# A change to a kernel

A Trainium2 kernel in raw Bass for eight cores. Each change is traced through the code before it is run; then its result is given, and at the end why.

## The reference

~~~python
import jax, jax.numpy as jnp
from jax import lax
import numpy as np
D_MODEL = 1024
BATCH = 8
SEQ = 8192
DEPTH = 1
DEC_BATCH = 32
DEC_SEQ = 2048
PAST_LEN = 128
MIX_WIDTH = D_MODEL
W_A = MIX_WIDTH // 2
W_B = MIX_WIDTH - W_A
HEAD_DIM = 64
N_HEADS_A = W_A // HEAD_DIM
N_HEADS_B = W_B // HEAD_DIM
CONV_A = 3
CONV_B = 31
RMS_EPS = 1e-6
LN_EPS = 1e-5
IN_COLS = 4 * W_A + 3 * W_B
SPLITS = (W_A, 2 * W_A, 3 * W_A, 4 * W_A, 4 * W_A + W_B, 4 * W_A + 2 * W_B)
kernel_name = "hybrid_gated_conv_conformer_encoder"
def rmsnorm(x, g):
    xf = x.astype(jnp.float32)
    y = xf * lax.rsqrt(jnp.mean(xf * xf, axis=-1, keepdims=True) + RMS_EPS)
    return (y * g.astype(jnp.float32)).astype(x.dtype)
def dwconv(x, w):
    k = w.shape[0]
    pad = k // 2
    return lax.conv_general_dilated(
        x, w[:, None, :].astype(x.dtype), window_strides=(1,), padding=[(pad, pad)],
        dimension_numbers=("NWC", "WIO", "NWC"), feature_group_count=x.shape[-1])
def head_layernorm(x, g, b):
    bsz, L, _ = x.shape
    xf = x.astype(jnp.float32).reshape(bsz, L, N_HEADS_B, HEAD_DIM)
    mu = jnp.mean(xf, axis=-1, keepdims=True)
    var = jnp.mean(jnp.square(xf - mu), axis=-1, keepdims=True)
    y = ((xf - mu) * lax.rsqrt(var + LN_EPS)).reshape(bsz, L, W_B)
    return (y * g.astype(jnp.float32) + b.astype(jnp.float32)).astype(x.dtype)
def mixer_layer(x, c, norm_g, w_ada, b_ada, w_in, conv_a_w, conv_b_w, conv_b_b, ln_g, ln_b, w_out):
    mod = jax.nn.silu(c) @ w_ada + b_ada
    shift, scale, gate = jnp.split(mod, 3, axis=-1)
    h = rmsnorm(x, norm_g) * (1.0 + scale[:, None, :]) + shift[:, None, :]
    p = h @ w_in
    a_in, a_b, a_c, a_z, b_v, b_g, b_z = jnp.split(p, SPLITS, axis=-1)
    y_a = a_b * dwconv(a_c * a_in, conv_a_w) * jax.nn.silu(a_z)
    u = b_v * jax.nn.sigmoid(b_g)
    u = dwconv(u, conv_b_w) + conv_b_b
    y_b = jax.nn.silu(head_layernorm(u, ln_g, ln_b)) * jax.nn.silu(b_z)
    y = jnp.concatenate([y_a, y_b], axis=-1) @ w_out
    return x + gate[:, None, :] * y
def run_trunk(x, c, norm_g, w_ada, b_ada, w_in, conv_a_w, conv_b_w, conv_b_b, ln_g, ln_b, w_out, final_g):
    for l in range(DEPTH):
        x = mixer_layer(x, c, norm_g[l], w_ada[l], b_ada[l], w_in[l], conv_a_w[l],
                        conv_b_w[l], conv_b_b[l], ln_g[l], ln_b[l], w_out[l])
    return rmsnorm(x, final_g)
def setup_inputs(seed: int = 0) -> dict:
    key = jax.random.key(seed)
    ks = jax.random.split(key, 16)
    f32 = jnp.float32
    D = D_MODEL
    x_prompt = jax.random.normal(ks[0], (BATCH, SEQ, D), f32)
    x_sample = jax.random.normal(ks[1], (DEC_BATCH, DEC_SEQ, D), f32)
    c_prompt = jax.random.normal(ks[2], (BATCH, D), f32)
    c_sample = jax.random.normal(ks[3], (DEC_BATCH, D), f32)
    norm_g = 1.0 + 0.02 * jax.random.normal(ks[4], (DEPTH, D), f32)
    w_ada = jax.random.normal(ks[5], (DEPTH, D, 3 * D), f32) * (D ** -0.5)
    b_ada = 0.02 * jax.random.normal(ks[6], (DEPTH, 3 * D), f32)
    w_in = jax.random.normal(ks[7], (DEPTH, D, IN_COLS), f32) * (D ** -0.5)
    conv_a_w = jax.random.normal(ks[8], (DEPTH, CONV_A, W_A), f32) * (CONV_A ** -0.5)
    conv_b_w = jax.random.normal(ks[9], (DEPTH, CONV_B, W_B), f32) * (CONV_B ** -0.5)
    conv_b_b = 0.02 * jax.random.normal(ks[10], (DEPTH, W_B), f32)
    ln_g = 1.0 + 0.02 * jax.random.normal(ks[11], (DEPTH, W_B), f32)
    ln_b = 0.02 * jax.random.normal(ks[12], (DEPTH, W_B), f32)
    w_out = jax.random.normal(ks[13], (DEPTH, MIX_WIDTH, D), f32) * (MIX_WIDTH ** -0.5)
    final_g = 1.0 + 0.02 * jax.random.normal(ks[14], (D,), f32)
    return {"x_prompt": x_prompt, "x_sample": x_sample, "c_prompt": c_prompt, "c_sample": c_sample,
            "norm_g": norm_g, "w_ada": w_ada, "b_ada": b_ada, "w_in": w_in,
            "conv_a_w": conv_a_w, "conv_b_w": conv_b_w, "conv_b_b": conv_b_b,
            "ln_g": ln_g, "ln_b": ln_b, "w_out": w_out, "final_g": final_g}
def reference(x_prompt, x_sample, c_prompt, c_sample, norm_g, w_ada, b_ada, w_in,
              conv_a_w, conv_b_w, conv_b_b, ln_g, ln_b, w_out, final_g):
    y_prompt = run_trunk(x_prompt, c_prompt, norm_g, w_ada, b_ada, w_in, conv_a_w,
                         conv_b_w, conv_b_b, ln_g, ln_b, w_out, final_g)
    y_sample = run_trunk(x_sample, c_sample, norm_g, w_ada, b_ada, w_in, conv_a_w,
                         conv_b_w, conv_b_b, ln_g, ln_b, w_out, final_g)
    return (y_prompt, y_sample)
~~~

## The kernel

This version passes the check below. Parts that the changes do not touch are left out, as marked.

~~~python
import contextlib
import numpy as np
import concourse.bass as bass
import concourse.mybir as mybir
from concourse.bass_utils import run_bass_kernel_spmd
F32 = mybir.dt.float32
BF16 = mybir.dt.bfloat16
AF = mybir.ActivationFunctionType
ALU = mybir.AluOpType
D = 1024
NT = 512
WA_ = 512
# ... lines 13 to 19 left out
PH = 8
MT = 1024
SH = 5
class Tracker:
# ... lines 24 to 39 left out
    def _sem(self, key):
        if key not in self.sems:
            self.nsem += 1
            self.sems[key] = self.stack.enter_context(self.nc.semaphore("sm%d" % self.nsem))
            self.count[key] = 0
        return self.sems[key]
    def _need(self, eng, evs):
        need = {}
        for ev in evs:
            if ev is None:
                continue
            k, v = ev
            if v > need.get(k, 0):
                need[k] = v
        for k, v in need.items():
            if self.waited[eng].get(k, 0) >= v:
                continue
            self.waited[eng][k] = v
            sem = self.sems[k]
            self.streams[eng].append(lambda e, sem=sem, v=v: e.wait_ge(sem, v))
    def _deps(self, eng, reads, writes):
        evs = []
        for b in reads:
            evs.append(self.lastw.get(b))
        for b in writes:
            evs.append(self.lastw.get(b))
# ... lines 66 to 73 left out
    def op(self, eng, fn, reads=(), writes=(), signal=True):
        self._touch(reads, writes)
        self._need(eng, self._deps(eng, reads, writes))
        self.pending[eng].append((tuple(reads), tuple(writes)))
        if signal:
            self.count[eng] += 1
            v = self.count[eng]
            sem = self.sems[eng]
            self.streams[eng].append(lambda e, fn=fn, sem=sem: fn(e).then_inc(sem, 1))
            ev = (eng, v)
            for rs, ws in self.pending[eng]:
                for b in rs:
                    self.readers.setdefault(b, []).append(ev)
                for b in ws:
                    self.lastw[b] = ev
                    self.readers[b] = []
            self.pending[eng] = []
        else:
            self.streams[eng].append(lambda e, fn=fn: fn(e))
    def dma(self, eng, fn, reads=(), writes=(), semkey=None):
        self._touch(reads, writes)
        self._sem(semkey)
        self._need(eng, self._deps(eng, reads, writes))
        self.count[semkey] += 16
        v = self.count[semkey]
        sem = self.sems[semkey]
        self.streams[eng].append(lambda e, fn=fn, sem=sem: fn(e).then_inc(sem, 16))
        ev = (semkey, v)
        for b in reads:
            self.readers.setdefault(b, []).append(ev)
        for b in writes:
            self.lastw[b] = ev
            self.readers[b] = []
        return ev
# ... lines 108 to 117 left out
class Ring:
# ... lines 119 to 121 left out
    def next(self, pin=False):
# ... lines 123 to 126 left out
        if pin:
            self.pinned.add(j)
        return self.bufs[j], (self.name, j)
    def unpin(self, key):
        self.pinned.discard(key[1])
def build_nc(seq_tiles=SEQ_TILES):
    nseq = len(seq_tiles)
    ntiles = sum(seq_tiles)
    nmac = ntiles // 2
    mac_seq, mac_first, mac_last, mac_halo = [], [], [], []
    nb = 0
    for s, n in enumerate(seq_tiles):
        for t in range(n // 2):
            mac_seq.append(s)
            mac_first.append(t == 0)
            mac_last.append(t == n // 2 - 1)
            if t == n // 2 - 1:
                mac_halo.append(None)
            else:
                mac_halo.append(nb)
                nb += 1
    HC = 16 * nb
    nc = bass.Bass("TRN2", target_bir_lowering=False)
    x_d = nc.dram_tensor("x", [ntiles * NT, D], F32, kind="ExternalInput").ap()
    cT_d = nc.dram_tensor("cT", [D, nseq], F32, kind="ExternalInput").ap()
    ng_d = nc.dram_tensor("ngT", [128, 8], F32, kind="ExternalInput").ap()
    wada_d = nc.dram_tensor("w_ada", [D, 3 * D], F32, kind="ExternalInput").ap()
    badaT_d = nc.dram_tensor("b_adaT", [128, 24], F32, kind="ExternalInput").ap()
    bgate_d = nc.dram_tensor("b_gate", [nseq, D], F32, kind="ExternalInput").ap()
    win_d = nc.dram_tensor("w_in", [D, INC], F32, kind="ExternalInput").ap()
# ... lines 157 to 161 left out
    wout_d = nc.dram_tensor("w_out", [D, D], F32, kind="ExternalInput").ap()
    fg_d = nc.dram_tensor("fg", [1, D], F32, kind="ExternalInput").ap()
    y_d = nc.dram_tensor("y", [ntiles * NT, D], F32, kind="ExternalOutput").ap()
    gate_d = nc.dram_tensor("gate_scratch", [nseq, D], F32).ap()
    u_d = nc.dram_tensor("u_scratch", [2, 512, PH, 128], BF16).ap()
    uh_d = nc.dram_tensor("uh_scratch", [512, PH, 2 * max(nb, 1)], BF16).ap()
# ... lines 168 to 170 left out
    with contextlib.ExitStack() as st:
# ... lines 172 to 177 left out
        w_out_sb = sb("w_out_sb", [128, 8, D], BF16)
        WC = Ring("wc", [sb("wc%d" % i, [128, 4 * SH * 128], BF16) for i in range(2)], T)
        V = sb("V", [128, 32, 132], BF16)
        VH = sb("VH", [128, 32, 2 * max(nb, 1)], BF16)
# ... lines 182 to 184 left out
        t1H = sb("t1H", [128, 4, max(nb, 1)], BF16)
        ga = sb("ga", [128, 4, PH, 128], BF16)
        gb = sb("gb", [128, 4, PH, 128], BF16)
        XN = Ring("xn", [sb("xn%d" % i, [128, PH, 128], BF16) for i in range(2)], T)
        BR = Ring("br", [sb("br%d" % i, [128, PH, 128], BF16) for i in range(2)], T)
# ... lines 190 to 203 left out
        fg_bc = sb("fg_bc", [128, D], F32)
        gate_bc = sb("gate_bc", [128, D], F32)
        xs = sb("xs", [128, 4, D + 2], BF16)
# ... lines 207 to 212 left out
        XB = Ring("xb", [sb("xb%d" % i, [128, D + 1], F32) for i in range(6)], T)
# ... lines 214 to 223 left out
        def small_load(t, d, key):
            T.dma("sync", lambda e: e.dma_start(out=t[:], in_=d), writes=[key], semkey=("ld", key))
        small_load(cT_sb, cT_d.rearrange("(k p) s -> p k s", p=128), "cT")
        identf, ifkey = TP.next(pin=True)
# ... lines 228 to 230 left out
        for xb in XB.bufs:
            T.op("vector", lambda e, xb=xb: e.memset(xb[:, D:D + 1], float(np.sqrt(RMS_EPS * D))), writes=["xeps"])
# ... lines 233 to 240 left out
        def load_w(blk, kh, after=()):
            c = slice(blk * NT, (blk + 1) * NT)
            k0 = kh * 4
            T.dma("gpsimd", lambda e: e.dma_start(out=w_in_sb[:, k0:k0 + 4, c],
                                                  in_=win_d[k0 * 128:(k0 + 4) * 128, c].rearrange("(k p) c -> p k c", p=128)),
                  reads=list(after), writes=[("w_in", blk, kh)], semkey=("wl", blk, kh))
        wo_st = {}
        def wo_load(n):
            kc, c = divmod(n, 4)
            w, wkey = wo_st[n] = WS.next(pin=True)
            T.dma("sync", lambda e: e.dma_start(out=w[:], in_=wout_d[kc * 128:(kc + 1) * 128, c * 256:(c + 1) * 256]),
                  writes=[wkey], semkey=("ws", wkey[1]))
        def wo_mul(n, eng="gpsimd"):
            kc, c = divmod(n, 4)
            w, wkey = wo_st.pop(n)
            T.op(eng, lambda e: e.tensor_tensor(out=w_out_sb[:, kc, c * 256:(c + 1) * 256], in0=w[:], in1=gate_bc[:, c * 256:(c + 1) * 256], op=ALU.mult),
                 reads=[wkey, "gate_bc"], writes=[("w_out", kc, c)])
            WS.unpin(wkey)
        def wo_step(n):
            wo_mul(n)
            if n + 3 < 32:
                wo_load(n + 3)
        a_bufs = {}
        def a_load(i, subs=range(4), after=()):
            m, q = divmod(i, 2)
            for sub in subs:
                xbuf, xkey = XB.next(pin=True)
                T.dma("sync", lambda e, xbuf=xbuf, r=4 * q + sub: e.dma_start(out=xbuf[:, 0:D], in_=x_v[m, r]),
                      reads=list(after), writes=[xkey], semkey=("xl", xkey[1]))
                a_bufs[sub] = (xbuf, xkey)
# ... lines 271 to 278 left out
        def a_scale(xbuf, xkey, dst, dkey, c, np_=128, eng="scalar"):
            if eng == "scalar":
                T.op("scalar", lambda e: e.activation(out=dst[0:np_], in_=xbuf[0:np_, 0:D], func=AF.Copy, scale=rsA[0:np_, c:c + 1]),
                     reads=[xkey, ("rsA", c)], writes=[dkey])
            else:
                T.op("gpsimd", lambda e: e.tensor_scalar(out=dst[0:np_], in0=xbuf[0:np_, 0:D], scalar1=rsA[0:np_, c:c + 1], scalar2=1.0,
                                                         op0=ALU.mult, op1=ALU.mult),
                     reads=[xkey, ("rsA", c)], writes=[dkey])
            XB.unpin(xkey)
# ... lines 288 to 290 left out
        def xbar(i, sub):
            hT = hTb[i % 2]
            T.dma("sync", lambda e: e.dma_start_transpose(out=hT[:, :, sub * 128:(sub + 1) * 128], in_=xs[:, sub, 0:D]),
                  reads=[("xs", sub)], writes=[("hTs", i % 2, sub)], semkey=("xt", i % 2, sub))
        def h_mod(i, kc, eng="scalar"):
            hT, s = hTb[i % 2], mac_seq[i // 2]
            r, w = [("hTs", i % 2, sub) for sub in range(4)] + ["gsT", "shT"], [("hT", i % 2, kc)]
            if eng == "scalar":
                T.op("scalar", lambda e: e.activation(out=hT[:, kc, :], in_=hT[:, kc, :], func=AF.Identity, scale=gsT[:, kc, s:s + 1],
                                                      bias=shT[:, kc, s:s + 1]), reads=r, writes=w)
            else:
                T.op("vector", lambda e: e.tensor_scalar(out=hT[:, kc, :], in0=hT[:, kc, :], scalar1=gsT[:, kc, s:s + 1],
                                                         scalar2=shT[:, kc, s:s + 1], op0=ALU.mult, op1=ALU.add), reads=r, writes=w)
        def turn_tile(i):
            hT, s = hTb[i % 2], mac_seq[i // 2]
            for kc in range(8):
                pb, pkey = PB.next()
                pt = pb[:].bitcast(BF16)
                for sub in range(4):
                    pe_transpose(xs[:, sub, kc * 128:(kc + 1) * 128], ("xs", sub), 128, pt, pkey, sub * 128, sub == 3)
# ... lines 311 to 320 stand in the diff
            xbuf, xkey = a_bufs[sub]
            c = a_square(xbuf, [xkey], xs[:, sub, 0:D + 1], ("xs", sub))
            a_scale(xbuf, xkey, xs[:, sub, 0:D], ("xs", sub), c, eng="gpsimd")
        order = [(blk, kh) for blk in (5, 4, 0, 2, 3, 1, 6) for kh in range(2)]
        mbank, mbkey = PB.next(pin=True)
        for kc in range(8):
            for third in (1, 0):
                xbuf, xkey = mod_load(kc, third)
                for h in range(2):
                    q = (1 - third) * 2 + h
                    T.op("tensor", lambda e, xbuf=xbuf, kc=kc, h=h, q=q: e.matmul(
                        mbank[32 * q:32 * q + 32, :], lhsT=scT[:, kc, :], rhs=xbuf[:, h * NT:(h + 1) * NT],
                        start=(kc == 0), stop=(kc == 7), tile_position=(0, 32 * q)),
                        reads=["scT", xkey], writes=[mbkey], signal=(h == 1))
                if (kc, third) == (5, 1):
                    for n, (blk, kh) in enumerate(order):
                        load_w(blk, kh, after=[xkey] if n == 0 else [])
# ... lines 338 to 343 left out
            if kc >= 4:
                for k2 in (2 * kc - 8, 2 * kc - 7):
                    pb, pkey = PB.next()
                    pt = pb[:].bitcast(BF16)
                    for sub in range(4):
                        pe_transpose(xs[:, sub, k2 * 128:(k2 + 1) * 128], ("xs", sub), 128, pt, pkey, sub * 128, sub == 3)
                    T.op("scalar", lambda e, pt=pt, k2=k2: e.activation(out=hTb[0][:, k2, :], in_=pt[:, 0:NT], func=AF.Copy),
                         reads=[pkey], writes=[("hT", 0, k2)])
        mbuf, mkey = TP.next(pin=True)
        T.op("vector", lambda e: e.tensor_copy(out=mbuf[:], in_=mbank[:]), reads=[mbkey], writes=[mkey])
        PB.unpin(mbkey)
# ... lines 355 to 359 left out
        for third, dst, dkey in ((1, gsT, "gsT"), (0, shT, "shT")):
            bias = badaT[:, third * 8:third * 8 + 8].rearrange("p (h b) -> p h b", h=2).unsqueeze(3).to_broadcast([128, 2, 4, nseq])
            T.op("vector", lambda e, third=third, dst=dst, bias=bias: e.tensor_tensor(
                out=dst[:].rearrange("p (h b) s -> p h b s", h=2), in0=mt5[:, 1 - third, :, :, 0:nseq], in1=bias, op=ALU.add),
                reads=[mtkey, "badaT"], writes=[dkey])
            if third == 1:
                T.op("vector", lambda e: e.tensor_tensor(out=gsT[:], in0=gsT[:], in1=ngT[:].unsqueeze(2).to_broadcast([128, 8, nseq]), op=ALU.mult),
                     reads=["gsT", "ngT"], writes=["gsT"])
        TP.unpin(mkey)
        TP.unpin(ifkey)
        for kc in range(8):
# ... lines 371 to 375 left out
        a_load(1, after=[("w_in", 5, 1)])
        T.dma("sync", lambda e: e.dma_start(out=wtap, in_=wt_d), writes=gbkeys, semkey=("ld", "wtap"))
# ... lines 378 to 381 left out
        def halo_load():
            for c0 in range(0, nb, 8):
                xbuf, xkey = XB.next(pin=True)
                nrow = 16 * min(8, nb - c0)
                xn, xnkey = XN.next(pin=True)
                bs = [(m, b) for m, b in enumerate(mac_halo) if b is not None and c0 <= b < c0 + 8]
                for m, b in bs:
                    T.dma("sync", lambda e, xbuf=xbuf, b=b, c0=c0, m=m: e.dma_start(
                        out=xbuf[16 * (b - c0):16 * (b - c0) + 16, 0:D], in_=x_d[(m + 1) * MT:(m + 1) * MT + 16, :]),
                        writes=[(xkey, b)] + ([xkey] if b == c0 else []), semkey=("hl", b))
                hal.append((c0, nrow, xbuf, xkey, xn[:].rearrange("p r c -> p (r c)"), xnkey, [xkey] + [(xkey, b) for m, b in bs]))
        def halo_scale():
            for c0, nrow, xbuf, xkey, xnf, xnkey, keys in hal:
                jb, jkey = TP.next()
                c = a_square(xbuf, keys, TPT[jkey[1]][:].bitcast(BF16)[:, 0:D + 1], jkey, nrow)
                a_scale(xbuf, xkey, xnf, xnkey, c, np_=nrow)
        def halo_turn():
            for k2 in range(8):
                pb, pkey = PB.next()
                pt = pb[:].bitcast(BF16)
                for n, (c0, nrow, xbuf, xkey, xnf, xnkey, keys) in enumerate(hal):
                    pe_transpose(xnf[0:nrow, k2 * 128:(k2 + 1) * 128], xnkey, nrow, pt, pkey, 16 * c0, n == len(hal) - 1)
                T.op("scalar", lambda e, pt=pt, k2=k2: e.activation(out=hTh(k2), in_=pt[:, 0:HC], func=AF.Copy),
                     reads=[pkey], writes=[("hh", k2)] + Vkeys)
            for c0, nrow, xbuf, xkey, xnf, xnkey, keys in hal:
                XN.unpin(xnkey)
            segs = {}
            for m, b in enumerate(mac_halo):
                if b is not None:
                    lo, hi = segs.get(mac_seq[m], (16 * b, 16 * b))
                    segs[mac_seq[m]] = (min(lo, 16 * b), max(hi, 16 * b + 16))
            hkeys = [("hh", kc) for kc in range(8)]
            for mt_, op in ((gsT, ALU.mult), (shT, ALU.add)):
                for s, (lo, hi) in segs.items():
                    hv = t1[:, :, 1, 0:3, :].rearrange("p j r n -> p j (r n)").rearrange("p j (k c) -> p j k c", k=2)[:, :, :, lo:hi]
                    T.op("gpsimd", lambda e, mt_=mt_, op=op, s=s, lo=lo, hi=hi, hv=hv: e.tensor_tensor(
                        out=hv, in0=hv, in1=mt_[:, :, s:s + 1].rearrange("p (j k) s -> p j k s", j=4).to_broadcast([128, 4, 2, hi - lo]), op=op),
# ... lines 419 to 428 stand in the diff
            T.dma("sync", lambda e: e.dma_start(out=wc_d[h], in_=w), reads=keys, writes=[("wcd", h)], semkey=("wcs", h))
        wc_slot = {}
        def wc_load(h):
            w, wkey = WC.next(pin=True)
# ... lines 433 to 440 stand in the diff
                gate_st["bias"] = TP.next(pin=True)
                bb, bk = gate_st["bias"]
                for q in range(4):
                    T.dma("sync", lambda e, q=q: e.dma_start(out=bb[32 * q:32 * q + nseq, 0:256], in_=bgate_d[:, q * 256:(q + 1) * 256]),
                          writes=[(bk, q)] + ([bk] if q == 0 else []), semkey=("gb", q))
            bank, bkey = gate_st["bank"]
            xbuf, xkey = gate_st[kc]
            for q in range(4):
                T.op("tensor", lambda e, q=q: e.matmul(
                    bank[32 * q:32 * q + 32, 0:256], lhsT=scT[:, kc, :], rhs=xbuf[:, q * 256:(q + 1) * 256],
                    start=(kc == 0), stop=(kc == 7), tile_position=(0, 32 * q)),
                    reads=["scT", xkey], writes=[bkey], signal=(q == 3))
            XB.unpin(xkey)
            if kc == 7:
                bb, bk = gate_st["bias"]
                for q in range(4):
# ... lines 457 to 459 left out
                    T.dma("sync", lambda e, q=q: e.dma_start(out=gate_d[:, q * 256:(q + 1) * 256], in_=bb[32 * q:32 * q + nseq, 0:256]),
                          reads=[bk, (bk, q)], writes=[("gate_d", q)], semkey=("st_gate", q))
                TP.unpin(bk)
                PB.unpin(bkey)
        def load_gate(s):
            T.dma("sync", lambda e: e.dma_start(out=gate_bc[:], in_=gate_d[s:s + 1, :].partition_broadcast(128)),
                  reads=[("gate_d", q) for q in range(4)], writes=["gate_bc"], semkey="ld_gate")
        def mm1(i, col0, n=NT):
            bank, bkey = PB.next()
            blk = col0 // NT
            if i is None:
                for kc in range(8):
                    T.op("tensor", lambda e, bank=bank, kc=kc: e.matmul(bank[:, 0:n], lhsT=w_in_sb[:, kc, col0:col0 + 128], rhs=hTh(kc),
                                                                        start=(kc == 0), stop=(kc == 7)),
                         reads=[("w_in", blk, kc // 4), ("hh", kc)] + Vkeys, writes=[bkey], signal=(kc == 7))
                return bank, bkey
            hT = hTb[i % 2]
            for kc in range(8):
                T.op("tensor", lambda e, bank=bank, kc=kc: e.matmul(bank[:, 0:n], lhsT=w_in_sb[:, kc, col0:col0 + 128], rhs=hT[:, kc, 0:n],
                                                                    start=(kc == 0), stop=(kc == 7)),
                     reads=[("w_in", blk, kc // 4), ("hT", i % 2, kc)] + ([("hTs", i % 2, sub) for sub in range(4)] if kc == 7 else []),
# ... lines 481 to 493 left out
        def gated_rows(grp, m, q, j):
            if m == nmac - 1 and q == 1:
                return hTb[0][:, 4 * grp + j, :], ("hT", 0, 4 * grp + j)
            return (gb if grp else ga)[:, j, 4 * q:4 * q + 4, :].rearrange("p r n -> p (r n)"), ("gb" if grp else "ga", j, q)
# ... lines 498 to 501 left out
        KIND = {"glu": (5, 4, AF.Tanh, 0.5), "a1": (0, 2, AF.Copy, 1.0), "a2": (3, 1, AF.Silu, 1.0)}
        def second(kind, i, j, t, tkey, bank, bkey):
            if kind == "glu":
                u_mul(j, t, tkey, bank, bkey)
            elif kind == "a1":
# ... lines 507 to 510 left out
        def pair_half(kind, i, j, h):
            ba, bb_, func, scale = KIND[kind]
            bank, bkey = mm1(i, (bb_ if h else ba) * NT + j * 128)
            if h == 0:
                t, tkey = half[kind] = TP.next(pin=True)
                act_to(t, tkey, bank, bkey, func, scale)
            else:
                t, tkey = half.pop(kind)
                second(kind, i, j, t, tkey, bank, bkey)
                TP.unpin(tkey)
        def pair(kind, i, j):
            pair_half(kind, i, j, 0)
            pair_half(kind, i, j, 1)
        def pair_all(kind, i, mid=None):
            ba, bb_, func, scale = KIND[kind]
            held = []
            for j in range(4):
                bank, bkey = mm1(i, ba * NT + j * 128)
                t, tkey = TP.next(pin=True)
                act_to(t, tkey, bank, bkey, func, scale)
                held.append((t, tkey))
            if mid is not None:
                mid()
            for j in range(4):
# ... lines 535 to 537 left out
                TP.unpin(tkey)
        def halo_pairs(kind):
            ba, bb_, func, scale = KIND[kind]
            for j in range(4):
# ... lines 542 to 545 left out
                if kind == "glu":
                    uh, uhkey = halo_u
# ... lines 548 to 551 left out
                    T.dma("sync", lambda e, j=j: e.dma_start(out=uh_d[j * 128:(j + 1) * 128],
                                                             in_=uh[:, j * HC:(j + 1) * HC].rearrange("p (s n) -> p s n", s=PH)),
                          reads=[uhkey, (uhkey, j)], writes=[("uhd", j)], semkey=("uh", j))
# ... lines 555 to 559 left out
        def halo_back():
            for j in range(4):
                T.dma("sync", lambda e, j=j: e.dma_start(out=VH[:, 8 * j:8 * j + 8, :],
                                                         in_=uh_d[j * 128:(j + 1) * 128].rearrange("(g c) s n -> (c s) g n", c=16)),
                      reads=[("uhd", j)], writes=[("VH", j)], semkey=("vh", j))
        def u_store(i, j):
            m, q = divmod(i, 2)
            T.dma("sync", lambda e: e.dma_start(out=u_d[m % 2, j * 128:(j + 1) * 128, 4 * q:4 * q + 4, :],
                                                in_=u_sb[:, j, :].rearrange("p (s n) -> p s n", s=4)),
                  reads=[("u", j)], writes=[("ud", m % 2, q, j)], semkey=("us", q, j))
        def v_left(m):
            if mac_first[m]:
                T.op("gpsimd", lambda e: e.memset(V[:, :, 0:2], 0.0), writes=["Vl"])
            else:
                T.op("gpsimd", lambda e: e.tensor_copy(out=V[:, :, 0:2], in_=V[:, :, 128:130]), reads=[("V", j) for j in range(4)], writes=["Vl"])
        def v_right(m):
            b = mac_halo[m]
            if b is None:
                T.op("gpsimd", lambda e: e.memset(V[:, :, 130:132], 0.0), writes=["Vr"])
            else:
                T.op("gpsimd", lambda e: e.tensor_copy(out=V[:, :, 130:132], in_=VH[:, :, 2 * b:2 * b + 2]), reads=[("VH", j) for j in range(4)], writes=["Vr"])
        def v_load(m, j):
            T.dma("sync", lambda e: e.dma_start(out=V[:, 8 * j:8 * j + 8, 2:130],
                                                in_=u_d[m % 2, j * 128:(j + 1) * 128].rearrange("(g c) s n -> (c s) g n", c=16)),
                  reads=[("ud", m % 2, 0, j), ("ud", m % 2, 1, j)], writes=[("V", j)], semkey=("vl", j))
# ... lines 585 to 587 left out
        def tick():
            for st_ in list(lnq):
# ... lines 590 to 595 left out
        def conv(m, h):
            j = h // 2
            bank, bkey = PB.next(pin=True)
            w, wkey = wc_slot.pop(h)
            for g in range(4):
                for k in range(SH):
                    T.op("tensor", lambda e, g=g, k=k: e.matmul(
                        bank[:, g * 128:(g + 1) * 128], lhsT=V[:, 4 * h + g, k:k + 128], rhs=w[:, (g * SH + k) * 128:(g * SH + k + 1) * 128],
                        start=(k == 0), stop=(k == SH - 1)),
                        reads=[wkey, ("V", j), "Vl", "Vr"], writes=[bkey], signal=(g == 3 and k == SH - 1))
            WC.unpin(wkey)
            ob = []
            ls, lskey = LS.next(pin=True)
# ... lines 609 to 617 left out
            def evac():
                if spare(TP) < 2:
                    return False
                ob.extend(TP.next(pin=True))
# ... lines 622 to 624 left out
                PB.unpin(bkey)
# ... lines 626 to 630 left out
            def square():
                sqb.extend(SQ.next(pin=True))
                T.op("scalar", lambda e: e.activation(out=sqb[0][:], in_=ob[0], func=AF.Square, scale=0.125), reads=[ob[1]], writes=[sqb[1]])
            def var():
                T.op("vector", lambda e: e.reduce_sum(out=ls[:, 2, :], in_=sqb[0][:].rearrange("p (r c) -> p r c", r=PH), axis=mybir.AxisListType.X),
                     reads=[sqb[1], lskey], writes=[lskey])
                SQ.unpin(sqb[1])
            def scale():
                if h % 2 == 0:
                    if spare(XN) < 1:
                        return False
                    xb_.extend(XN.next(pin=True))
# ... lines 643 to 649 left out
                TP.unpin(ob[1])
                LS.unpin(lskey)
            steps = [evac, lambda: (mean(), centre()) and None, square, var, scale]
            if h % 2 == 1:
                got = []
                def turn():
                    if len(BR.pinned) == len(BR.bufs):
                        return False
                    got.extend(BR.next(pin=True))
                    br, brkey = got
                    xn, xnkey = xb_
                    T.dma("sync", lambda e: e.dma_start_transpose(out=br[:], in_=xn[:].rearrange("p r c -> p (r c)")),
                          reads=[xnkey, (xnkey, 0), (xnkey, 1)], writes=[brkey], semkey=("yt", brkey[1]))
                    XN.unpin(xnkey)
                    return None
                tts = {}
                def swish(q):
                    def f():
# ... lines 668 to 670 left out
                        tts[q] = TP.next(pin=True)
# ... lines 672 to 675 left out
                        if q == 1:
                            BR.unpin(brkey)
                        return None
                    return f
                def gated(q):
                    def f():
# ... lines 682 to 686 left out
                        TP.unpin(ttkey)
# ... lines 688 to 692 left out
            lnq.append(steps)
# ... lines 694 to 699 left out
        def t1_rows1(m):
# ... lines 701 to 708 left out
        def t1_rows0(m):
# ... lines 710 to 717 left out
        def conv_a(m, q, j, eng="vector"):
# ... lines 719 to 721 left out
            def tap0():
                if spare(TP) < 2:
                    return False
                box.extend(TP.next(pin=True))
                acc, akey = box
                T.op(eng, lambda e: e.tensor_scalar(out=acc, in0=tv[:, 0:NT], scalar1=caT[:, j * KA:j * KA + 1], scalar2=None, op0=ALU.mult),
                     reads=tr, writes=[akey])
            def tap(k):
                acc, akey = box
                T.op(eng, lambda e, k=k: e.scalar_tensor_tensor(out=acc, in0=tv[:, k * 128:k * 128 + NT],
# ... lines 732 to 734 left out
            def gate():
                acc, akey = box
                gv, gkey = gated_rows(0, m, q, j)
                T.op(eng, lambda e: e.tensor_tensor(out=gv, in0=acc, in1=gv, op=ALU.mult),
                     reads=[akey, gkey], writes=[gkey])
                ready.add((0, m, q, j))
                TP.unpin(akey)
            lnq.append([tap0, lambda: tap(1), lambda: tap(2), gate])
        d_bufs = {}
        def d_load(m, q, sub):
            xbuf, xkey = XB.next(pin=True)
            T.dma("sync", lambda e: e.dma_start(out=xbuf[:, 0:D], in_=x_v[m, 4 * q + sub]), writes=[xkey], semkey=("xl", xkey[1]))
            d_bufs[(m, q, sub)] = (xbuf, xkey)
        fin = []
        def d_group(m, q, n):
            sub, h = divmod(n, 2)
            r = 4 * q + sub
            bank, bkey = PB.next()
            for kc in range(8):
                assert (kc // 4, m, q, kc % 4) in ready
                gv, gkey = gated_rows(kc // 4, m, q, kc % 4)
                T.op("tensor", lambda e, kc=kc, gv=gv: e.matmul(
                    bank[:], lhsT=gv[:, sub * 128:(sub + 1) * 128], rhs=w_out_sb[:, kc, h * NT:(h + 1) * NT],
                    start=(kc == 0), stop=(kc == 7)),
                    reads=[gkey, ("w_out", kc, 2 * h), ("w_out", kc, 2 * h + 1)], writes=[bkey], signal=(kc == 7))
            tick()
            xbuf, xkey = d_bufs[(m, q, sub)]
            T.op("vector", lambda e: e.tensor_tensor(out=xbuf[:, h * NT:(h + 1) * NT], in0=bank[:], in1=xbuf[:, h * NT:(h + 1) * NT], op=ALU.add),
                 reads=[bkey, xkey], writes=[xkey])
            if h == 1:
# ... lines 765 to 767 left out
                T.op("scalar", lambda e: e.activation(out=TPT[jkey[1]][:].bitcast(BF16)[:, 0:D + 1], in_=xbuf[:], func=AF.Square, scale=1.0 / 32, accum_out=ssE[:, c:c + 1]),
                     reads=[xkey, "xeps"], writes=[jkey, ("ssE", c)])
                fin.append((xbuf, xkey, m, r, c))
        fin2 = []
        def d_pow():
# ... lines 773 to 775 left out
            fin2.append((xbuf, xkey, m, r, c))
        def d_finish():
            xbuf, xkey, m, r, c = fin2.pop(0)
            T.op("vector", lambda e: e.scalar_tensor_tensor(out=xbuf[:, 0:D], in0=xbuf[:, 0:D], scalar=rsE[:, c:c + 1], in1=fg_bc[:],
                                                            op0=ALU.mult, op1=ALU.mult),
                 reads=[xkey, ("rsE", c), "fg_bc"], writes=[xkey])
            stq.append((xbuf, xkey, m, r))
        stq = []
        def y_store():
            xbuf, xkey, m, r = stq.pop(0)
            T.dma("sync", lambda e: e.dma_start(out=y_v[m, r], in_=xbuf[:, 0:D]),
                  reads=[xkey], writes=[("ydram", xkey[1])], semkey=("xst", xkey[1]))
            XB.unpin(xkey)
        def last_of_seq(m):
            return mac_last[m] and m + 1 < nmac
        def a_next(i, n):
            if n < 4:
                xbuf, xkey = a_bufs[n]
                a_bufs[n] = (xbuf, xkey, a_square(xbuf, [xkey], xs[:, n, 0:D + 1], ("xs", n)))
            if 1 <= n < 5:
                xbuf, xkey, c = a_bufs[n - 1]
                a_scale(xbuf, xkey, xs[:, n - 1, 0:D], ("xs", n - 1), c)
# ... lines 798 to 804 stand in the diff
            pm = m - 1
            for f in ev.get(lo - 1, ()):
# ... lines 807 to 813 stand in the diff
                if g < 8:
                    j, h = divmod(g, 2)
                    pair_half("glu", i, j, h)
                elif g < 16:
                    j, h = divmod(g - 8, 2)
                    pair_half("a1", i, j, h)
# ... lines 820 to 828 stand in the diff
                elif g < 36:
                    zb(i, g - 32)
                else:
                    zb(i - 1, g - 40)
                for f in ev.get(g, ()):
                    f()
        def events(i):
            m, q = divmod(i, 2)
            pm = m - 1
            nxt = i + 1 if i + 1 < ntiles else None
            last = i == ntiles - 1
            ev = {}
            def at(g, f, *a):
                ev.setdefault(g, []).append(lambda: f(*a))
            if q == 1 and i > 1:
                at(-1, v_left, m)
                at(-1, v_right, m)
                at(-1, t1_rows1, m)
            for j in range(4):
                if i > 1:
                    at(2 * j + 1, u_store, i, j)
                    if q == 1:
                        at(2 * j + 5, v_load, m, j)
            if q == 1 and i > 1:
                at(15, t1_rows0, m)
            if q == 1:
                cg = LAST if last else CONV if i > 1 else CONV_0
                if i > 1:
                    at(5, wc_load, 0)
                    at(5, wc_load, 1)
                for n, g in enumerate(cg):
                    at(g, conv, m, n)
                    if n + 2 < 8:
                        at(g, wc_load, n + 2)
            if nxt is not None and i > 0:
                for n in range(6 if i > 1 else 0):
                    at(1 + 2 * n, a_next, nxt, n)
                for n in range(8):
                    at((24 if i > 1 else 28) + n, h_mod, nxt, n)
            if pm >= 0:
                for sub in range(4):
                    if last:
                        continue
                    at((-1, -1, 9, 11)[sub], d_load, pm, q, sub)
                    at(18 + 2 * sub, d_pow)
# ... lines 874 to 885 stand in the diff
                    for j in range(4):
                        at(2 * j, conv_a, pm, 0, j)
                        at(25 + 2 * j, conv_a, pm, 1, j)
            if last:
                for j in range(4):
                    at(32 + j, conv_a, m, 0, j)
                    at(25 + 2 * j, conv_a, m, 1, j)
            if i + 2 < ntiles and i > 0:
                for sub in range(4):
                    at((27, 29, 31, 33)[sub] if pm >= 0 else 32 + sub, a_load, i + 2, (sub,))
            return ev
        halo_u = BR.next(pin=True)
        halo_u = (halo_u[0][:].rearrange("p r c -> p (r c)"), halo_u[1])
        pair_all("glu", 0)
        for n in range(5):
            a_next(1, n)
        for j in range(4):
            u_store(0, j)
        halo_load()
        wc_build(0, "gpsimd")
        wc_build(1, "vector")
        held = []
        for j in range(4):
            bank, bkey = mm1(0, j * 128)
# ... lines 910 to 933 stand in the diff
        T.dma("sync", lambda e: e.dma_start(out=cbb_bc[:], in_=cbb_d.partition_broadcast(128)), writes=["cbb"], semkey="ld_cbb")
        T.dma("sync", lambda e: e.dma_start(out=fg_bc[:], in_=fg_d.partition_broadcast(128)), writes=["fg_bc"], semkey="ld_fg")
# ... lines 936 to 974 stand in the diff
        loads = [(a, b, sub) for a, b in rows for sub in range(4)]
        while stq:
            y_store()
        for _ in range(6):
            d_load(*loads.pop(0))
        k = 0
        for a, b in rows:
            if a == m and b == 0:
                while lnq:
                    tick()
            for n in range(8):
                d_group(a, b, n)
                if k >= 2 and k % 2 == 0:
                    d_pow()
                if k >= 4 and k % 2 == 0:
                    d_finish()
# ... lines 991 to 995 left out
            if a == m - 1 and last_of_seq(a):
                load_gate(mac_seq[m])
                for n in range(3):
                    wo_load(n)
                for n in range(32):
                    wo_step(n)
# ... lines 1002 to 1010 left out
def _core_inputs(k, x_prompt, x_sample, c_prompt, c_sample, shared):
    xs4 = x_sample[4 * k:4 * k + 4].reshape(-1, D)
# ... lines 1013 to 1027 left out
def _shared(norm_g, w_ada, b_ada, w_in, conv_a_w, conv_b_w, conv_b_b, ln_g, ln_b, w_out, final_g):
    f = lambda a: np.ascontiguousarray(np.asarray(a, dtype=np.float32))
    return {
# ... lines 1031 to 1033 left out
        "b_gate": f(np.asarray(b_ada)[0][2 * D:].reshape(1, D).repeat(5, axis=0)),
        "w_in": f(np.asarray(w_in)[0]),
# ... lines 1036 to 1040 left out
        "w_out": f(np.asarray(w_out)[0]),
        "fg": f(np.asarray(final_g).reshape(1, D)),
    }
def kernel(x_prompt, x_sample, c_prompt, c_sample, norm_g, w_ada, b_ada, w_in,
           conv_a_w, conv_b_w, conv_b_b, ln_g, ln_b, w_out, final_g):
# ... lines 1046 to 1049 left out
    shared = _shared(norm_g, w_ada, b_ada, w_in, conv_a_w, conv_b_w, conv_b_b, ln_g, ln_b, w_out, final_g)
    nc = build_nc(SEQ_TILES)
    in_maps = [_core_inputs(k, x_prompt, x_sample, c_prompt, c_sample, shared) for k in range(N_CORES)]
    res = run_bass_kernel_spmd(nc, in_maps, core_ids=list(range(N_CORES)))
    y_prompt = np.empty_like(x_prompt)
    y_sample = np.empty_like(x_sample)
    for k in range(N_CORES):
        y = res.results[k]["y"]
        y_prompt[k] = y[:8192]
        y_sample[4 * k:4 * k + 4] = y[8192:].reshape(4, 2048, D)
    return (y_prompt, y_sample)
~~~

## The check

Each version is built for the chip and then run in the instruction-level simulator with its race detector on. The run must end, and the outputs must be finite and agree with the reference within bounds. A version can fail by a data race, a semaphore race, a deadlock, NaN or inf, wrong values, a read of memory that it has not written, or a refusal by the build. The simulator fills memory that was never written with NaN and refuses most reads of bytes that still belong to an earlier tile.

## Change 1, to the kernel above

~~~diff
--- before.py
+++ after.py
@@ -311,10 +311,10 @@
                 T.op("vector", lambda e, pt=pt, kc=kc: e.tensor_scalar(out=hT[:, kc, :], in0=pt[:, 0:NT], scalar1=gsT[:, kc, s:s + 1],
                                                                        scalar2=shT[:, kc, s:s + 1], op0=ALU.mult, op1=ALU.add),
                      reads=[pkey, "gsT", "shT"], writes=[("hT", i % 2, kc)])
-        def mod_load(kc, third, pin=False):
+        def mod_load(kc, third, pin=False, after=()):
             xbuf, xkey = XB.next(pin=pin)
             T.dma("sync", lambda e: e.dma_start(out=xbuf[:, 0:D], in_=wada_d[kc * 128:(kc + 1) * 128, third * D:(third + 1) * D]),
-                  writes=[xkey], semkey=("xl", xkey[1]))
+                  reads=list(after), writes=[xkey], semkey=("xl", xkey[1]))
             return xbuf, xkey
         a_load(0)
         for sub in range(4):
@@ -419,10 +419,12 @@
                         reads=hkeys + ["gsT", "shT"], writes=hkeys + Vkeys)
         NWC = 4 * SH * 128
         wc_stage = [(w[:], [("wc", n)]) for n, w in enumerate(WC.bufs)]
-        wc_stage.append((ga[:].rearrange("p j r n -> p (j r n)")[:, 0:NWC], [("ga", j, q) for j in range(4) for q in range(2)]))
-        wc_stage.append((V[:].rearrange("p g c -> p (g c)")[:, 0:NWC], [("V", j) for j in range(4)] + ["Vl", "Vr"]))
+        wflat = w_out_sb[:].rearrange("p k c -> p (k c)")
+        for n in range(3):
+            wc_stage.append((wflat[:, n * NWC:(n + 1) * NWC], [("w_out", kc, c) for kc in range(8) for c in range(4)
+                                                              if n * NWC < kc * D + c * 256 + 256 and kc * D + c * 256 < (n + 1) * NWC]))
         def wc_build(h, eng):
-            w, keys = wc_stage[h % 4]
+            w, keys = wc_stage[h if h < 5 else h - 3]
             T.op(eng, lambda e: e.tensor_tensor(
                 out=w.rearrange("p (a c) -> p a c", c=16), in0=wtap[:, h * 160:(h + 1) * 160].unsqueeze(2).to_broadcast([128, 160, 16]),
                 in1=mask[:].unsqueeze(1).to_broadcast([128, 160, 16]), op=ALU.mult), reads=gbkeys + ["mask"], writes=keys)
@@ -433,8 +435,8 @@
             T.dma("sync", lambda e: e.dma_start(out=w[:], in_=wc_d[h]), reads=[("wcd", h)], writes=[wkey], semkey=("wcl", wkey[1]))
             wc_slot[h] = (w, wkey)
         gate_st = {}
-        def gate_load(kc):
-            gate_st[kc] = mod_load(kc, 2, pin=True)
+        def gate_load(kc, after=()):
+            gate_st[kc] = mod_load(kc, 2, pin=True, after=after)
         def gate_piece(kc):
             if kc == 0:
                 gate_st["bank"] = PB.next(pin=True)
@@ -798,7 +800,7 @@
             if 2 <= n < 6 and i > 2:
                 xbar(i, n - 2)
         CONV = (14, 17, 20, 23, 25, 27, 29, 31)
-        CONV_0 = (17, 20, 23, 42, 24, 27, 30, 32)
+        CONV_0 = (11, 13, 15, 41, 43, 26, 29, 32)
         LAST = (9, 11, 13, 15, 33, 35, 25, 26)
         def period(i, ev, lo=0):
             m, q = divmod(i, 2)
@@ -807,7 +809,7 @@
                 f()
             order = list(range(lo, 36))
             if i == 1:
-                order = list(range(8, 24)) + list(range(40, 44)) + list(range(24, 36))
+                order = list(range(8, 16)) + list(range(40, 44)) + list(range(24, 36))
             if i == ntiles - 1:
                 order = list(range(16)) + list(range(32, 36)) + list(range(24, 32))
             for g in order:
@@ -820,9 +822,6 @@
                 elif g < 24:
                     if pm >= 0:
                         d_group(pm, q, g - 16)
-                    elif q == 1:
-                        j, h = divmod(g - 16, 2)
-                        pair_half("a2", 0, j, h)
                 elif g < 32:
                     j, h = divmod(g - 24, 2)
                     pair_half("a2", i, j, h)
@@ -874,12 +873,12 @@
                     at(20 + 2 * sub, d_finish)
                     at(22 + 2 * sub, y_store)
                 if q == 1 and last_of_seq(pm) and not last:
-                    at(24, load_gate, mac_seq[m])
+                    at(8, load_gate, mac_seq[m])
                     for n in range(3):
-                        at(25, wo_load, n)
+                        at(22, wo_load, n)
                 if (q == 1 and last_of_seq(pm) or q == 0 and pm > 0 and last_of_seq(pm - 1)) and not last:
                     for n in range(32):
-                        k, g = divmod(29 + n * 20 // 32, 36)
+                        k, g = divmod(24 + n * 26 // 32, 36)
                         if k == 1 - q:
                             at(g, wo_step, n)
                 if q == 0:
@@ -910,24 +909,30 @@
             t, tkey = TP.next(pin=True)
             act_to(t, tkey, bank, bkey, AF.Copy)
             held.append((t, tkey))
+        wc_build(2, "gpsimd")
         turn_tile(1)
+        wc_build(3, "gpsimd")
         for j in range(4):
             pair("glu", 1, j)
             u_store(1, j)
             if j == 1:
-                wc_build(2, "gpsimd")
-            if j == 2:
-                wc_build(3, "vector")
-        halo_scale()
+                halo_scale()
+        if nb:
+            halo_turn()
         for j in range(4):
             bank, bkey = mm1(0, 2 * NT + j * 128)
             t, tkey = held[j]
             second("a1", 0, j, t, tkey, bank, bkey)
             TP.unpin(tkey)
-        if ntiles > 2:
-            a_load(2, after=[("w_in", 1, 1)])
+        for j in range(4):
+            v_load(0, j)
+        wc_load(0)
+        wc_load(1)
+        for n in range(6):
+            gate_load(n, after=[("w_in", 1, 1)] if n == 0 else [])
+        for j in range(4):
+            pair("a2", 0, j)
         if nb:
-            halo_turn()
             halo_pairs("glu")
             halo_pairs("a1")
             halo_back()
@@ -936,39 +941,39 @@
         ev = events(1)
         def at(g, f, *a):
             ev.setdefault(g, []).insert(0, lambda: f(*a))
-        for h, g, eng in ((4, 8, "gpsimd"), (5, 9, "vector"), (6, 11, "gpsimd"), (7, 12, "vector")):
-            at(g, wc_build, h, eng)
-        at(13, wc_load, 0)
-        for j in range(4):
-            at(13, v_load, 0, j)
-        at(14, wc_load, 1)
+        P = list(range(8, 16)) + list(range(40, 44)) + list(range(24, 36))
+        for h, p, eng in ((4, 0, "gpsimd"), (5, 1, "vector"), (6, 3, "gpsimd"), (7, 4, "vector")):
+            at(P[p], wc_build, h, eng)
         if ntiles > 2:
+            for sub in range(4):
+                at(P[3 + sub], a_load, 2, (sub,))
             for n in range(5):
-                at(10 + 2 * n, a_next, 2, n)
+                at(P[6 + 2 * n], a_next, 2, n)
             for sub in range(4):
-                at(43, xbar, 2, 3 - sub)
-        at(15, t1_rows1, 0)
-        at(15, BR.unpin, halo_u[1])
-        at(15, t1_rows0, 0)
-        at(15, v_right, 0)
-        at(15, v_left, 0)
+                at(P[15], xbar, 2, 3 - sub)
+        at(P[0], BR.unpin, halo_u[1])
+        at(P[1], v_right, 0)
+        at(P[1], v_left, 0)
+        at(P[7], t1_rows1, 0)
+        at(P[7], t1_rows0, 0)
         for n in range(8):
-            at((14, 14, 17, 19, 20, 22, 41, 42)[n], gate_load, n)
-            at((40, 41, 42, 43, 24, 25, 26, 27)[n], gate_piece, n)
-        at(28, load_gate, 0)
+            if n > 5:
+                at(P[n - 5], gate_load, n)
+            at(P[n], gate_piece, n)
+        at(P[9], load_gate, 0)
         for n in range(3):
-            at(29, wo_load, n)
+            at(P[10], wo_load, n)
+        wo_at = {n: 12 + n * 26 // 32 for n in range(32)}
         for n in range(32):
-            g = 32 + n * 20 // 32
-            if g < 36:
-                at(g, wo_step, n)
+            if wo_at[n] < 24:
+                ev.setdefault(P[wo_at[n]], []).append(lambda n=n: wo_step(n))
         period(1, ev, 8)
-        wo_rest = [n for n in range(32) if 32 + n * 20 // 32 >= 36]
         for i in range(2, ntiles):
             ev = events(i)
             if i == 2:
-                for n in wo_rest:
-                    ev.setdefault(n * 20 // 32 - 4, []).append(lambda n=n: wo_step(n))
+                for n in range(32):
+                    if wo_at[n] >= 24:
+                        ev.setdefault(wo_at[n] - 24, []).append(lambda n=n: wo_step(n))
             period(i, ev)
         m = nmac - 1
         rows = [(m - 1, 1)] * (m > 0) + [(m, 0), (m, 1)]
~~~

### Trace

1. The diff in order.
   - `mod_load` and `gate_load` gain `after`, which adds reads on a sync DMA into an `XB` slot.
   - `wc_stage` drops `ga` and `V` and takes three 2560-element slices of `w_out_sb`. The index becomes `h if h < 5 else h - 3`.
   - `CONV_0` and the period-1 order change, and groups 16..23 of period 1 go away.
   - For later sequences, `load_gate` moves 24 to 8, `wo_load` 25 to 22, and `wo_step` starts at 24 with slope 26/32.
   - Before period 1, builds 2 and 3, `halo_scale` and `halo_turn` move earlier. `v_load`, `wc_load` 0 and 1, six gate loads and `a2` of tile 0 come in, and `a_load(2)` goes out.
   - Period 1 events are placed through `P`, and the rest of `wo_step` spills into tile 2.

2. Staging slices. `w_out_sb` is 8 x 1024 = 8192 elements and 3 x 2560 = 7680 fits. Do the key lists match the bytes? Slice 0 is 0..2559: kc 0, kc 1, kc 2 with c 0,1. Slice 1 is 2560..5119: kc 2 c 2,3, kc 3, kc 4. Slice 2 is 5120..7679: kc 5, kc 6, kc 7 c 0,1. No block straddles a boundary.
   Builds 0..4 use stages 0..4; builds 5, 6, 7 use 2, 3, 4. Build 5 writes the keys the store of `wc_d[2]` reads, so gpsimd or vector waits on `("wcs", 2)`. The later `wo_mul` writes the same `("w_out", kc, c)` keys and waits likewise.

3. `wtap` and its lifetime. Builds read `gbkeys`; the last is build 7 at `P[4]`. The first printed group that produces `gb` is `zb(0)` at 40 = `P[8]`. `a2` of tile 0 now runs early, and its target `ga` is no longer staging. `gated_rows` confirms `ga` for group 0.

4. Weights for the convolution. `P` is 8..15 at positions 0..7, 40..43 at 8..11, 24..35 at 12..23. `CONV_0` lands at positions 3, 5, 7, 9, 11, 14, 17, 20. `wc_load(n + 2)` follows conv n: loads 2..7 at 3, 5, 7, 9, 11, 14. Builds 4..7 are at 0, 1, 3, 4, each before its load. The two `WC` slots are pinned by loads 0 and 1, and each conv unpins one before the next load. The first `wc_load` writes `("wc", 0)`, which waits for the store out of that slot.

5. `V` contents at conv 0 (position 3). `v_load(0, j)` follows `u_store` of tiles 0 and 1 and reads both `("ud", 0, q, j)` keys. `v_right` and `v_left` are at `P[1]`, after `halo_back`, covering columns 0:2 and 130:132. All 132 columns have a writer.
   Does the early `v_load` destroy the halo activations still needed by `halo_pairs`? The modulation view with `hkeys` is `t1[:, :, 1, 0:3, :]`, so they live in `t1`, not in `V`. If `Vkeys` names `V`, only extra waits result.

6. `halo_turn` now precedes the `a1` product of tile 0. Could that product overwrite the halo rows? They sit in the q = 1 half of `t1`, and tile 0 is q = 0. The writing line of `second` is left out. `t1_rows1` and `t1_rows0` are separate steps for the border rows, which fits a product that writes only its own rows. Tile 1's own `a1` comes at groups 8..15, after both `halo_pairs`.

7. `XB` pins, six buffers. SEQ_TILES of 16, 4, 4, 4, 4 gives nb = 7 + 4 = 11, so `halo_load` takes two slots. `halo_scale` releases them inside the glu loop, and tile 1's four went in `a_next(1, n)`. Gate loads 0..5 then pin all six.
   `at` inserts at the front, so `gate_load(6)` at `P[1]` runs before piece 1; piece 0 at `P[0]` already freed one. `gate_load(7)` at `P[2]` uses the slot of piece 1. After `P[2]` one is free. At `P[3]`..`P[6]` each piece frees one first and `a_load(2, sub)` takes one. After `P[7]` two are free and four hold tile 2. These release by `P[14]`, before `a_load(3)` at 32 = `P[20]`.

8. Tile 2 input. `a_next(2, n)` is at positions 6, 8, 10, 12, 14; the loads were at 3..6. `xbar(2, ...)` is at `P[15]` = group 27, and `h_mod(2, n)` starts at 28. Does the transpose overwrite `hTb[0]` while tile 0 reads it? The last reader is `zb(0)` at positions 8..11. `mm1` puts the `("hTs", 0, sub)` reads on its kc = 7 matmul, so the DMA waits for it. The Trainium skill's TensorE page says matmuls complete in program order, which covers kc 0..6.

9. Gate and `w_out`. Piece 7 at `P[7]` stores `gate_d`, `load_gate(0)` at `P[9]` reads it, loads start at `P[10]` and steps at position 12. `wo_at` runs 12..37; values from 24 go to tile 2 at groups 0..13. `d_group` begins at 16.
   For later sequences, 24 + n*26//32 runs 24..49. Groups 24..35 follow the old sequence's last `d_group` at 23, and the remainder lands at 0..13 of the next even tile, again before 16. `load_gate` at group 8 waits on the readers of `gate_bc`, long finished.

10. Does dropping 16..23 lose an event? `events(1)` places only convs, `wc_load`, `h_mod` at 28..35 and `a_load` at 32..35. Every `CONV_0` group is in the new order. The removed `a2` of tile 0 is done before the period, so `("ga", j, 0)` exists for `conv_a(0, 0, j)` in tile 2.

11. Pinned resources of the layer-norm queue. Relative to the end of the period, the old odd convs stood at 4, 10, 15, 20 and the new stand at 5, 9, 14, 20, with `zb(0)` at 8 and `zb(1)` at 20 in both. The densest spacing is two groups, as in `LAST`. The gate bank and bias are held over positions 0..7, where at most three convs have started. `halo_turn` unpins both `XN` slots before any conv, and `BR` frees `halo_u` at `P[0]`. The sizes of `TP` and `LS` are left out, so this stays a small risk.

12. Deadlock on the sync queue: the new wait of `gate_load(0)` is on `("w_in", 1, 1)`, a gpsimd DMA recorded long before. Every other wait also points to an earlier recorded operation, and no group leaves an unsignalled matmul behind. No cycle forms.

13. Forecast: no fault is found. The riskiest new access is `v_load(0, j)` together with the earlier `halo_turn`. The line placing the halo data at `t1[:, :, 1, 0:3, :]` closes the overlap with `V`. What remains open is the hidden ring sizes and the hidden lines of `second`.

Verdict before the run: it passes the check (chance of passing: 81 in 100).

### Result

The version passed the check. It also gave the right result on a Trainium2 chip.

## Why change 1 passed

A near version produced NaN or inf:

~~~text
NonfiniteError: gate_scratch has 131072 nan elements, 100%
~~~

From that version to this one (the hunks that bear on the fault; 5 others are left out):

~~~diff
--- before.py
+++ after.py
@@ -956,20 +958,21 @@
         at(P[7], t1_rows0, 0)
         for n in range(8):
-            at(P[(3, 3, 5, 7, 9, 11, 11, 12)[n]], gate_load, n)
-            at(P[10 + n], gate_piece, n)
-        at(28, load_gate, 0)
+            if n > 5:
+                at(P[n - 5], gate_load, n)
+            at(P[n], gate_piece, n)
+        at(P[9], load_gate, 0)
         for n in range(3):
-            at(29, wo_load, n)
+            at(P[10], wo_load, n)
+        wo_at = {n: 12 + n * 26 // 32 for n in range(32)}
         for n in range(32):
-            g = 32 + n * 20 // 32
-            if g < 36:
-                at(g, wo_step, n)
+            if wo_at[n] < 24:
+                ev.setdefault(P[wo_at[n]], []).append(lambda n=n: wo_step(n))
         period(1, ev, 8)
-        wo_rest = [n for n in range(32) if 32 + n * 20 // 32 >= 36]
         for i in range(2, ntiles):
             ev = events(i)
             if i == 2:
-                for n in wo_rest:
-                    ev.setdefault(n * 20 // 32 - 4, []).append(lambda n=n: wo_step(n))
+                for n in range(32):
+                    if wo_at[n] >= 24:
+                        ev.setdefault(wo_at[n] - 24, []).append(lambda n=n: wo_step(n))
             period(i, ev)
         m = nmac - 1
~~~

The easiest place to break is the order of the gate store and its broadcast load. For each key that an operation reads, `_deps` looks up `self.lastw.get(b)`, so a load recorded before its store finds `None` there and adds no wait for that store. This rule comes from the code.

`gate_piece(7)` holds the stores into `gate_d`, which is `gate_scratch`. Here it is at `P[7]`, while `at(P[9], load_gate, 0)` is recorded later. The load then reads `("gate_d", q)` with real writers and waits for their semaphores.

The near version shows the other order. With `at(P[10 + n], gate_piece, n)`, piece 7 stands at `P[17]`, which is group 29. Its load was still `at(28, load_gate, 0)`, which is `P[16]`, one group earlier. So `load_gate(0)` had no wait for those stores and read DRAM that nothing had written. The message names `gate_scratch` and 131072 NaN elements. That is 128 x 1024, the size of `gate_d[s:s + 1, :].partition_broadcast(128)`, and 100% fits a scratch not yet written.

In the kernel before the change, the pieces ended at group 27 and the load stood at 28, so the same group number was safe there.

The six early gate loads let the pieces start at `P[0]`. Piece 0 frees an `XB` slot before `gate_load(6)`, and each later request finds a free one.

The trace in hindsight. The forecast was right. Step 9 decided it: piece 7 at `P[7]`, load at `P[9]`, first `wo_step` at position 12. Step 13 ranked `v_load(0, j)` as riskiest, but the near run broke at the gate load.

One step is false in part. Step 11 says "The densest spacing is two groups, as in `LAST`". Two is right for the new `CONV_0`, at positions 3, 5, 7, 9, 11, 14, 17, 20. `LAST` stands at 9, 11, 13, 15, 17, 19, 21, 22, so its densest spacing is one.

Steps 3 and 6 rested on left-out lines (where `wtap` lies, what `second` writes), and step 11 on hidden ring sizes. The pass, and the correct chip result, settle those doubts for this schedule.

To carry over. When a software schedule moves a producer or its consumer and waits come from the last recorded writer, convert both to positions in the real group order and check that the final store is recorded before the first load.
